# A change to a kernel

A Trainium2 kernel in raw Bass. Each change is traced through the code before it is run; then its result is given, and at the end why.

## The inputs

From the reference program:

~~~python
D_MODEL = 1024
BATCH = 1
SEQ = 256
DEPTH = 2
GRID_W = 64
ROPE_THETA = 10000.0
BLK = 128
N_BRANCH = 4
HEAD_DIM = 64
BRANCH_W = 512
LN_EPS = 1e-5
NEG_INF = -1e30
SWA_HEADS = 8
SWA_KV_HEADS = 2
SWA_WINDOW = 128
MLA_HEADS = 8
MLA_Q_RANK = 384
MLA_KV_RANK = 256
MLA_NOPE = 64
MLA_ROPE = 32
MLA_V = 64
DIFF_HEADS = 4
DIFF_QK = 64
DIFF_V = 128
NAT_HEADS = 8
NAT_KR_MAX = 8
NAT_KC = 16
PEER_HEADS = 8
PEER_NKEYS = 128
PEER_EXPERTS = PEER_NKEYS * PEER_NKEYS
PEER_DKEY = 256
PEER_TOPK = 16
PEER_TOK_BLK = 128
DN_ALPHA = (2 * DEPTH) ** 0.25
DN_BETA = (8 * DEPTH) ** -0.25
IN_WIDTHS = (
    SWA_HEADS * HEAD_DIM, SWA_KV_HEADS * HEAD_DIM, SWA_KV_HEADS * HEAD_DIM,
    MLA_Q_RANK, MLA_KV_RANK, MLA_ROPE,
    DIFF_HEADS * 2 * DIFF_QK, DIFF_HEADS * 2 * DIFF_QK, DIFF_HEADS * DIFF_V,
    NAT_HEADS * HEAD_DIM, NAT_HEADS * HEAD_DIM, NAT_HEADS * HEAD_DIM,
)
IN_SPLITS = tuple(int(v) for v in np.cumsum(IN_WIDTHS)[:-1])
D_IN = int(sum(IN_WIDTHS))
D_FF = 2816
def setup_inputs(seed=0):
    out = dict(first_inputs(seed))
    for name, value in second_inputs(seed + 1).items():
        if name != "x":
            out[name + "_2"] = value
    return out
def setup_inputs(seed=0):
    import zlib
    import numpy as np
    out = dict(_drawn_inputs(seed))
    spreads = {}
    factors = {'ada_b': 4.914,
     'swa_sink': 8.0,
     'mla_q_norm': 8.0,
     'mla_q_up': 7.953,
     'mla_kv_norm': 8.0,
     'mla_kv_up': 3.57,
     'diff_lambda_q1': 8.0,
     'diff_lambda_k1': 8.0,
     'diff_lambda_q2': 8.0,
     'diff_lambda_k2': 8.0,
     'diff_subln': 8.0,
     'nat_rpb': 8.0,
     'w_gate': 2.84,
     'ada_b_2': 3.763,
     'norm_mix_2': 8.0,
     'norm_ffn_2': 6.911,
     'gdn_norm_2': 8.0,
     'pool_scale_2': 2.851,
     'att_q_norm_2': 8.0,
     'att_k_norm_2': 8.0,
     'ffn_conv_b_2': 24.926}
    for name, (base, spread) in spreads.items():
        noise = np.random.default_rng([zlib.crc32(name.encode()), seed]).standard_normal(out[name].shape)
        drawn = base * np.exp(spread * noise) if base else spread * noise
        out[name] = jnp.asarray(drawn.astype(out[name].dtype))
    for name, factor in factors.items():
        out[name] = (out[name] * factor).astype(out[name].dtype)
    return out
~~~

## The kernel

This version passes the check below. Parts that the changes do not touch are left out, as marked.

~~~python
import itertools
import math
from contextlib import ExitStack, contextmanager
import concourse.bass as bass
from concourse import mybir
F32 = mybir.dt.float32
U32 = mybir.dt.uint32
FR = mybir.dt.float32r
ACT = mybir.ActivationFunctionType
ALU = mybir.AluOpType
AX = mybir.AxisListType
REDUCE = bass.bass_isa.ReduceOp
P = 128
D = 1024
T = 256
TB = T // P
KD = D // P
DEPTH = 2
NEG = -1e30
LN_EPS = 1e-5
RMS_EPS = 1e-6
# ... lines 22 to 31 left out
class Chain:
    def __init__(self, engine, sem, base=0):
        self.engine, self.sem, self.base, self.n = engine, sem, base, 0
# ... lines 35 to 38 left out
class Stage:
    def __init__(self, nc, name, stack):
        self.nc, self.name, self.stack, self.sems = nc, name, stack, []
    def sb(self, name, shape, dt=F32):
        return self.stack.enter_context(self.nc.sbuf_tensor(f"{self.name}_{name}", shape, dt))
    def ps(self, name, shape, dt=F32):
        return self.stack.enter_context(self.nc.psum_tensor(f"{self.name}_{name}", shape, dt))
    def sem(self, name):
        s = self.stack.enter_context(self.nc.semaphore(f"{self.name}_{name}"))
        self.sems.append(s)
        return s
@contextmanager
def stage(nc, name):
    with ExitStack() as stack:
        s = Stage(nc, name, stack)
        yield s
        for sem in s.sems:
            nc.gpsimd.sem_clear(sem)
        nc.all_engine_barrier()
def row_of(dram_row):
    return dram_row.partition_broadcast(P)
def rows_first(w):
    return w.rearrange("(k p) n -> p k n", p=P)
class Ahead:
    def __init__(self, nc, stack, name, shapes, slots, sources=None, tiles=None, side="left"):
        self.sources = sources
        def tile(n, shape):
            return stack.enter_context(nc.sbuf_tensor(f"{name}_{n}", shape, F32, side=side))
        self.tiles = tiles or [[tile(f"w{j}_{u}", shape) for j, shape in enumerate(shapes)] for u in range(slots)]
        self.loaded = [stack.enter_context(nc.semaphore(f"{name}_loaded{u}")) for u in range(slots)]
        self.slots, self.adds = slots, 16 * len(shapes)
# ... lines 70 to 72 left out
    def load(self, sync, n, slot, sources):
        for tile, src in zip(self.tiles[slot], sources(n)):
            sync.dma_start(tile[:], src).then_inc(self.loaded[slot], 16)
class Room:
    def __init__(self, memory):
        self.memory, self.at = memory, 0
    def tile(self, *sizes):
        n = math.prod(sizes)
        flat = self.memory[:, self.at:self.at + n]
        self.at += n
        names = "abcd"[:len(sizes)]
        return flat.rearrange(f"p ({' '.join(names)}) -> p {' '.join(names)}", **dict(zip(names, sizes))) if len(sizes) > 1 else flat
class Parts:
    def __init__(self, nc, stack, name, shape):
        self.hi = stack.enter_context(nc.sbuf_tensor(f"{name}_hi", shape, FR))
        self.lo = stack.enter_context(nc.sbuf_tensor(f"{name}_lo", shape, FR))
    def write_hi(self, act, at, value):
        return act.activation(self.hi[at], value, ACT.Copy)
    def write_lo(self, dve, at, value):
        return dve.tensor_tensor(self.lo[at], value, self.hi[at].bitcast(F32), ALU.subtract)
class SharedParts(Parts):
    def __init__(self, hi, lo):
        self.hi, self.lo = hi, lo
# ... lines 96 to 99 left out
class Pieces:
    K = 4
    def __init__(self, s, pre, name, NW):
        self.pre = pre
        s.sems += pre.loaded
        self.parts = [Parts(s.nc, s.stack, f"{s.name}_{name}{v}", [P, self.K, NW]) for v in range(2)]
        self.hi_done, self.split, self.used = s.sem(name + "_hi_done"), s.sem(name + "_split"), s.sem(name + "_used")
    def load(self, sync, q, slot):
        sync.wait_ge(self.split, q - (self.pre.slots - 1))
        self.pre.load(sync, q, slot, self.pre.sources)
    def hi(self, act, q, slot, v, loads):
        act.wait_ge(self.pre.loaded[slot], loads * 16)
        act.wait_ge(self.used, q + 1)
        self.parts[v].write_hi(act, slice(None), self.pre.tiles[slot][0][:]).then_inc(self.hi_done, 1)
    def lo(self, dve, q, slot, v, loads):
# ... lines 115 to 227 stand in the diff
        self.silu, self.ada_w, self.ada_b, self.mods = silu, ada_w, ada_b, mods
        self.w = room.tile(2, 2, self.CW)
        self.bias = room.tile(self.CW)
        self.acc = room.tile(self.CW)
        self.total = self.w[:, 0, 0]
        self.w_in = [s.sem("mod_w_in0"), s.sem("mod_w_in1")]
        self.ready, self.added, self.summed = s.sem("mod_ready"), s.sem("mod_added"), s.sem("mod_summed")
        self.bias_in, self.stored = s.sem("mod_bias_in"), s.sem("mod_stored")
        self.begun = s.sem("mod_begun")
    def begin_vector(self, dve):
        dve.memset(self.bias[:], 0.0).then_inc(self.ready, 1)
        dve.sem_inc(self.added, 1)
    def begin_pool(self, pool):
        pool.sem_inc(self.summed, 1)
    def begin_act(self, act):
        act.sem_inc(self.stored, 16)
    def load(self, sync, unit, m, col, q):
        at = bass.ds(col, self.CW)
        if q == 0:
            sync.wait_ge(self.ready, 1)
            sync.wait_ge(self.added, unit * KD + 1)
            sync.wait_ge(self.stored, unit * 16 + 16)
            sync.dma_start(self.bias[0:1], self.ada_b[m].unsqueeze(0)[:, at]).then_inc(self.bias_in, 16)
# ... lines 251 to 271 left out
MIX_COLS, FFN_COLS = 0, 3 * D
MIX_GATE, FFN_GATE = 2 * D, 5 * D
def stay_awake(pe, out, left, right, times):
    for _ in range(times):
        pe.matmul(out, left, right, start=True, stop=True)
class TurnedNorm:
    def __init__(self, s, g, x, row, gain_cols, uP, uT, u, banks):
        self.g, self.x, self.row, self.gain_cols, self.rms = g, x, row, gain_cols, gain_cols is not None
        self.uP, self.uT, self.u = uP, uT, u
        self.ps = banks.rearrange("p b h (k t) -> p b (h k) t", k=KD // 2)
        self.st = s.sb("norm_st", [P, TB, 2, 6])
        self.mv = s.sb("norm_mv", [P, TB, 2])
        self.sd = s.sb("norm_sd", [P, TB, 1])
        self.rstd = s.sb("norm_rstd", [P, TB, 1])
        self.minus = s.sb("norm_minus", [P, 1])
        self.gain = s.sb("norm_gain", [P, KD])
        self.scale = s.sb("norm_scale", [P, KD])
        self.rows = s.sb("norm_rows", [2 * KD, P])
        self.cols = s.sb("norm_cols", [P, 2 * KD])
        self.row_in, self.gain_in, self.row_turned, self.cols_done = (s.sem("norm_row_in"), s.sem("norm_gain_in"),
                                                                      s.sem("norm_row_turned"), s.sem("norm_cols_done"))
        self.stats_done, self.root_done, self.rstd_done = s.sem("norm_stats_done"), s.sem("norm_root_done"), s.sem("norm_rstd_done")
        self.u_done = [s.sem(f"norm_u_done{b}") for b in range(TB)]
        self.turned, self.uT_vector, self.uT_act, self.hi_done = (s.sem("norm_turned"), s.sem("norm_uT_vector"),
                                                                  s.sem("norm_uT_act"), s.sem("norm_hi_done"))
    def load(self, sync):
        sync.dma_start(self.rows[:], self.row.rearrange("(k p) -> k p", p=P)).then_inc(self.row_in, 16)
        if self.rms:
            sync.dma_start(self.gain[:], self.gain_cols).then_inc(self.gain_in, 16)
# ... lines 301 to 308 stand in the diff
                mm = pe.transpose(self.ps[:, b, k], self.u[:, b, k * P:(k + 1) * P], self.g.ident[:])
            mm.then_inc(self.turned, 1)
    def columns(self, dve, link):
        dve.wait_ge(self.row_turned, 1)
        link(dve.tensor_copy(self.cols[:], self.ps[:, 0, 0, 0:2 * KD]))
        link(dve.tensor_scalar_add(self.scale[:], self.cols[:, KD:2 * KD], 1.0))
        if self.rms:
            dve.wait_ge(self.gain_in, 16)
            link(dve.tensor_tensor(self.scale[:], self.scale[:], self.gain[:], ALU.mult))
        dve.sem_inc(self.cols_done, 1)
    def stats(self, dve, link, b):
        x, sd = self.x, self.sd[:, b]
        if self.rms:
            dve.tensor_tensor_reduce(out=self.u[:, b], in0=x[:, b], in1=x[:, b], scale=1.0 / D, scalar=RMS_EPS,
                                     op0=ALU.mult, op1=ALU.add, accum_out=sd).then_inc(self.stats_done, 1)
        else:
# ... lines 325 to 327 left out
            dve.tensor_scalar_add(sd, self.mv[:, b, 1:2], LN_EPS).then_inc(self.stats_done, 1)
    def root(self, act, b):
        act.wait_ge(self.stats_done, b + 1)
        act.activation(self.sd[:, b], self.sd[:, b], ACT.Sqrt).then_inc(self.root_done, 1)
    def first_factors(self, dve, link):
# ... lines 333 to 338 left out
    def first_rows(self, act):
        act.wait_ge(self.rstd_done, 1)
        act.activation(self.u[:, 0], self.x[:, 0], ACT.Identity, bias=0.0 if self.rms else self.minus[:],
                       scale=self.rstd[:, 0]).then_inc(self.u_done[0], 1)
    def second_rows(self, dve, link):
        dve.wait_ge(self.root_done, 2)
        link(dve.reciprocal(self.rstd[:, 1], self.sd[:, 1]))
        for h in range(2):
# ... lines 347 to 352 left out
            ins.then_inc(self.u_done[1], 1)
    def half_on_vector(self, dve, b):
        dve.wait_ge(self.turned, 2 * b + 1)
        for k in range(0, 4):
            ins = dve.tensor_scalar(self.uT[:, k, b * P:(b + 1) * P], self.ps[:, b, k], self.scale[:, k:k + 1], self.cols[:, k:k + 1],
                                    ALU.mult, ALU.add)
        ins.then_inc(self.uT_vector, 1)
    def half_on_act(self, act, b):
        act.wait_ge(self.turned, 2 * b + 2)
        act.wait_ge(self.cols_done, 1)
        for k in range(4, KD):
            ins = act.activation(self.uT[:, k, b * P:(b + 1) * P], self.ps[:, b, k], ACT.Identity, bias=self.cols[:, k:k + 1],
                                 scale=self.scale[:, k:k + 1])
        ins.then_inc(self.uT_act, 1)
    def high(self, act, b):
        for h, done in enumerate((self.uT_vector, self.uT_act)):
            act.wait_ge(done, b + 1)
            at = (slice(None), slice(h * 4, h * 4 + 4), slice(b * P, (b + 1) * P))
            self.uP.write_hi(act, at, self.uT[at]).then_inc(self.hi_done, 1)
    def low(self, dve, b):
        for h in range(2):
# ... lines 374 to 471 stand in the diff
        pe.wait_ge(ready, b + 1)
        for c0 in range(0, chunks, 4):
            for c in range(c0, min(c0 + 4, chunks)):
                mm = pe.transpose(ps[:, bank, (c - c0) * P:(c - c0 + 1) * P], src[:, b, c * P:(c + 1) * P], ident[:])
            mm.then_inc(turned, 1)
            bank += 1
def turn_out(act, ps, dst, chunk0, chunks, turned, done=None, first=0):
    bank = first
    for b in range(TB):
        for c0 in range(0, chunks, 4):
            n = min(4, chunks - c0)
            act.wait_ge(turned, bank - first + 1)
# ... lines 484 to 488 left out
def weight_pieces(w, NW):
    cols = rows_first(w)
# ... lines 491 to 500 left out
def project_and_prepare(nc, name, g, xP, pre, proj, scratch, qsw, q_gain, kv_gain, q_up, kv_up, mq, mkv, kcat, rope64, rope32):
    NW, HALVES, CHUNKS = IN_W, 2, len(IN_ORDER)
# ... lines 503 to 506 left out
    with stage(nc, name) as s:
        pieces = Pieces(s, pre, "piece", NW)
        gain = s.sb("gain", [P, Q_RANK + KV_RANK])
# ... lines 510 to 514 left out
        sd = s.sb("sd", [P, TB, 2])
        rstd = s.sb("rstd", [P, TB, 2])
        ps = s.ps("ps", [P, 2, TB, 512])
# ... lines 518 to 521 left out
        gain_in, tab_in = s.sem("gain_in"), s.sem("tab_in")
        link_v, sums_done, root_done = s.sem("link_v"), s.sem("sums_done"), s.sem("root_done")
        cn_done, turned, cnT_done = s.sem("cn_done"), s.sem("turned"), s.sem("cnT_done")
# ... lines 525 to 688 left out
    STEPS = [(k, h) for k in KINDS for h in (range(0, 8, 2) if k == "mla" else range(4))]
# ... lines 690 to 750 left out
        mask_in, bias_in, row_in = s.sem("mask_in"), s.sem("bias_in"), s.sem("row_in")
        link_v, link_d, lam_sum, lam_exp, bias_done = (s.sem("link_v"), s.sem("link_d"), s.sem("lam_sum"),
                                                       s.sem("lam_exp"), s.sem("bias_done"))
        turned, qkT_done, qk_done = s.sem("turned"), s.sem("qkT_done"), s.sem("qk_done")
# ... lines 755 to 1037 left out
    CW, QUARTERS = 512, 4
    def __init__(self, s, units, silu, ada_w, ada_b, row_out, first):
        self.units, self.silu, self.first, self.row_out = units, silu, first, row_out
        self.cols, self.bias_row = rows_first(ada_w), ada_b.unsqueeze(0)
        self.w = s.sb("mod_w", [P, self.QUARTERS, 2, self.CW])
        self.bias = s.sb("mod_bias", [P, 2, self.CW])
        self.acc = s.sb("mod_acc", [P, 2, self.CW])
        self.total = s.sb("mod_total", [P, 2, self.CW])
        self.w_in = [s.sem(f"mod_w_in{q}") for q in range(self.QUARTERS)]
        self.bias_in = [s.sem(f"mod_bias_in{v}") for v in range(2)]
        self.ready, self.added, self.summed = s.sem("mod_ready"), s.sem("mod_added"), s.sem("mod_summed")
        self.begun = s.sem("mod_begun")
        self.stored = [s.sem(f"mod_stored{v}") for v in range(2)]
    def at(self, n):
        return slice(self.first + n * self.CW, self.first + (n + 1) * self.CW)
    def begin_vector(self, dve):
        dve.memset(self.bias[:], 0.0).then_inc(self.ready, 1)
# ... lines 1055 to 1063 left out
        acc = self.acc[:, n % 2]
# ... lines 1065 to 1084 left out
    def end_sync(self, sync):
        for v in range(2):
            sync.wait_ge(self.stored[v], 16 * ((self.units + 1 - v) // 2))
# ... lines 1088 to 1090 left out
    HK = Pieces.K // 2
    STEPS = D // NW * NB
    with stage(nc, name) as s:
        pieces = Pieces(s, pre, "piece", NW)
        work = MergeModulation(s, *mod)
        sig = s.sb("sig", [P, 2, TB, NW])
        part = s.sb("part", [P, TB, NW])
        ps_g = s.ps("ps_g", [P, 2, TB, NW])
        ps_b = s.ps("ps_b", [P, 2, TB, NW])
        sig_done, added, link_v = s.sem("sig_done"), s.sem("added"), s.sem("link_v")
# ... lines 1101 to 1137 left out
            def _(pool):
                for n in range(work.units):
                    work.sum(pool, n)
# ... lines 1141 to 1191 left out
    def __init__(self, s, x, y, gate_row, g_row, b_row, room=None):
        self.x, self.y, self.rows = x, y, (g_row, b_row)
        self.gate_row, self.gate_in = gate_row, s.sem("gate_in")
        room = room or Room(s.sb("rows", [P, (3 + TB) * D])[:])
        self.gate, self.g, self.b, self.r = room.tile(D), room.tile(D), room.tile(D), room.tile(TB, D)
        self.st = s.sb("st", [P, TB, 2, 6])
        self.mv = s.sb("mv", [P, TB, 2])
        self.sd = s.sb("sd", [P, TB, 1])
        self.rows_in, self.stats_done, self.root_done = s.sem("rows_in"), s.sem("stats_done"), s.sem("root_done")
    def load(self, sync):
        sync.dma_start(self.gate[:], row_of(self.gate_row)).then_inc(self.gate_in, 16)
        sync.dma_start(self.g[:], row_of(self.rows[0])).then_inc(self.rows_in, 16)
        sync.dma_start(self.b[:], row_of(self.rows[1])).then_inc(self.rows_in, 16)
    def root(self, act, b):
        act.wait_ge(self.stats_done, b + 1)
        act.activation(self.sd[:, b], self.sd[:, b], ACT.Sqrt).then_inc(self.root_done, 1)
    def weigh(self, dve, link, b, h):
        at = slice(h * 512, (h + 1) * 512)
# ... lines 1210 to 1212 left out
        link(dve.scalar_tensor_tensor(out=r, in0=self.x[:, b, at], scalar=DN_ALPHA, in1=r, op0=ALU.mult, op1=ALU.add))
# ... lines 1214 to 1219 left out
        link(dve.scalar_tensor_tensor(out=self.r[:, b], in0=self.r[:, b], scalar=self.mv[:, b, 0:1], in1=self.g[:],
                                      op0=ALU.subtract, op1=ALU.mult))
# ... lines 1222 to 1224 left out
        link(dve.scalar_tensor_tensor(out=self.x[:, b], in0=self.r[:, b], scalar=self.sd[:, b], in1=self.b[:],
                                      op0=ALU.mult, op1=ALU.add))
class GatedSum:
    def __init__(self, s, x, y, gate_row):
        self.x, self.y, self.gate_row = x, y, gate_row
        self.t = s.sb("t", [P, TB, D])
        self.gate = s.sb("gate", [P, D])
        self.gate_in = s.sem("gate_in")
    def load(self, sync):
        sync.dma_start(self.gate[:], row_of(self.gate_row)).then_inc(self.gate_in, 16)
    def weigh(self, dve, link, b, h):
        at = slice(h * 512, (h + 1) * 512)
# ... lines 1237 to 1243 left out
def turn_project_norm(nc, name, g, src, pre, x, gate_row, ln_rows, row, gain_cols, uP, uT, ahead, room=None, spare=None):
# ... lines 1245 to 1253 left out
        parts = [parts_of(q) for q in range(NQ)]
        hi_done, split = s.sem("hi_done"), s.sem("split")
# ... lines 1256 to 1259 left out
        norm = TurnedNorm(s, g, x, row, gain_cols, uP, uT, res.r if ln_rows else res.t, ps_t[:])
        turned, src_hi, src_done = s.sem("turned"), s.sem("src_hi"), s.sem("src_done")
        link_v, y_done = s.sem("link_v"), s.sem("y_done")
        with nc.Block() as block:
            @block.sync
            def _(sync):
                res.load(sync)
                norm.load(sync)
                for first in ahead:
                    first(sync)
# ... lines 1270 to 1366 left out
    WIDE, NARROW = 4, 4
# ... lines 1368 to 1393 left out
        row = s.sb("row", [P, 2, GRP, NKEYS])
        col = s.sb("col", [P, 2, GRP, NKEYS])
# ... lines 1396 to 1399 left out
        ps = s.ps("ps", [P, TB, 512])
# ... lines 1401 to 1405 left out
        link_v, shifted, exp_done, slots_done, turned = (s.sem("link_v"), s.sem("shifted"), s.sem("exp_done"),
                                                         s.sem("slots_done"), s.sem("turned"))
# ... lines 1408 to 1620 left out
    HK = KD // 2
    with stage(nc, name) as s:
        pre = Ahead(nc, s.stack, name, [[P, KD, P]], RING, sources, [[kept[:, j * IN_RING // RING:(j + 1) * IN_RING // RING].rearrange("p n t -> p (n t)").rearrange("p (k c) -> p k c", k=KD)] for j in range(RING)])
# ... lines 1624 to 1638 left out
        work = SpreadModulation(s, Room(kept[:, IN_RING:].rearrange("p n t -> p (n t)")), silu, *ada, mods)
# ... lines 1640 to 1644 left out
        assert sum(count for _, _, count in spread) == ROUNDS and TILES == ROUNDS * ROUND and RING == 2 and EARLY % RING == 0
# ... lines 1646 to 1717 left out
            def _(pool):
                def step(h, u, loads, unit, m, col):
                    if m is not None and u == 4:
                        work.sum(pool, unit)
                work.begin_pool(pool)
                rounds(pool, step)
# ... lines 1724 to 1813 left out
            uT = s.sb("uT", [P, KD, T])
        res = Residual(s, x, y, gate_row, *ln_rows)
        ps = s.ps("ps", [P, TB, 2, 4 * P])
        norm = TurnedNorm(s, g, x, row, gain_cols, uP, uT, res.r, ps[:])
        link_v = s.sem("link_v")
        with nc.Block() as block:
            @block.sync
            def _(sync):
                res.load(sync)
                norm.load(sync)
                for first in ahead:
                    first(sync)
            @block.tensor
            def _(pe):
                norm.turn_rows(pe)
                for b in range(TB):
                    norm.turn(pe, b)
                stay_awake(pe, y[:, 0, 0:T], g.ident[:], x[:, 0, 0:T], 7)
# ... lines 1832 to 1867 left out
    def __init__(self, nc, stack, name, wanted):
        self.tile = {n: stack.enter_context(nc.sbuf_tensor(f"{name}_{n}", shape, F32)) for n, (shape, src) in wanted.items()}
        self.sources = {n: src for n, (shape, src) in wanted.items()}
        self.loaded, self.all = stack.enter_context(nc.semaphore(f"{name}_loaded")), 16 * len(wanted)
# ... lines 1872 to 1886 left out
        ones = s.sb("ones", [P, P])
# ... lines 1888 to 1903 left out
        link_v, link_a, sq_done, n_done, root_done = s.sem("link_v"), s.sem("link_a"), s.sem("sq_done"), s.sem("n_done"), s.sem("root_done")
# ... lines 1905 to 2144 left out
            def _(sync):
                for first in ahead:
                    first(sync)
# ... lines 2148 to 2375 left out
            def _(sync):
                for q in range(pre.slots, CHUNKS * HALVES):
                    sync.wait_ge(pieces.split, q - (pre.slots - 1))
                    pre.load(sync, divmod(q, HALVES), q % pre.slots, pre.sources)
# ... lines 2380 to 2487 left out
            def _(pool):
                pool.wait_ge(in_, 32)
                for h in range(ATT_H):
                    if h >= 2:
                        pool.wait_ge(stt_done, h - 1)
                    pool.tensor_scalar(bias[:, h % 2], bias0[:], slope[:, h:h + 1], 1.0, ALU.mult, ALU.mult).then_inc(bias_done, 1)
# ... lines 2494 to 2599 left out
def conv_ffn(nc, name, g, hP, pre, pre_d, taps_d, bias_d, x, gate_row, following=None):
# ... lines 2601 to 2605 left out
    with stage(nc, name) as s:
# ... lines 2607 to 2646 left out
        with nc.Block() as block:
# ... lines 2648 to 2651 left out
                def load(n, slot):
                    sync.wait_ge(up_split, n * 2 + (2 - 2 * RING))
                    pre.load(sync, n, slot, pre.sources)
                    sync.wait_ge(down_split, n * 2 + (2 - 2 * RING))
                    pre_d.load(sync, n, slot, pre_d.sources)
# ... lines 2657 to 2695 left out
            def _(act):
# ... lines 2697 to 2701 left out
                def silu(n, slot, loads):
# ... lines 2703 to 2706 left out
                    act.activation(si[:, slot % 2], cv[:, slot % 2], ACT.Silu,
                                   bias=bias[:, bass.ds(n, 1)]).then_inc(silu_done, 1)
# ... lines 2709 to 2730 left out
            def _(dve):
# ... lines 2732 to 2770 left out
                for b in range(TB):
                    for h in range(2):
                        res.weigh(dve, link, b, h)
                    if norm:
                        norm.stats(dve, link, b)
                    if norm and b == 0:
                        norm.columns(dve, link)
                        norm.first_factors(dve, link)
                if norm:
                    norm.half_on_vector(dve, 0)
                    norm.second_rows(dve, link)
                    norm.low(dve, 0)
                    norm.half_on_vector(dve, 1)
# ... lines 2784 to 2798 stand in the diff
        with nc.Block() as block:
            @block.sync
            def _(sync):
                sync.dma_start(out.rearrange("a (b p) d -> p (a b) d", p=P), x[:]).then_inc(stored, 16)
                sync.wait_ge(stored, 16)
def first_mixer(nc, g, a, l, x, uP, mod, start, following):
    with ExitStack() as stack:
        merged = stack.enter_context(nc.sbuf_tensor(f"merged{l}", [P, TB, D], F32))
        with ExitStack() as middle:
            outP = Parts(nc, middle, f"branchT{l}", [P, 16, T])
            w_gate, w_branch = ([a[n][l][j] for j in range(4)] for n in ("w_gate", "w_branch"))
            turns = middle.enter_context(nc.sbuf_tensor(f"turns{l}", [P, MergeWeights.PER * Pieces.K * MergeWeights.NW], F32))
# ... lines 2811 to 2813 left out
            with ExitStack() as inner:
                def tile(name, shape):
                    return inner.enter_context(nc.sbuf_tensor(f"{name}{l}", shape, F32))
                proj = tile("proj", [P, TB, D_IN])
                room = Room(turns[:])
                qsw = room.tile(TB, 512)
                mq = room.tile(TB, MLA_H * MLA_QK)
                mkv = room.tile(TB, MLA_H * 2 * NOPE)
                kcat = room.tile(TB, MLA_H, MLA_QK)
# ... lines 2823 to 2829 stand in the diff
                attend(nc, f"attend{l}", g, proj, qsw, mq, mkv, kcat, tile("branches", [P, TB, 2048]), (a["k_swa_mask"], a["k_nat_mask"]),
                       a["nat_rpb"][l], a["swa_sink"][l],
                       [a[f"diff_lambda_{n}"][l] for n in ("q1", "k1", "q2", "k2")], a["k_lam"][l],
                       a["diff_subln"][l], outP, merge_w.first)
            out_w = out_weights(nc, middle, f"mix_out{l}", a["w_out"][l])
            merge_branches(nc, f"merge{l}", uP, outP, merge_w, merged, mod, out_w.first)
            turn_project_norm(nc, f"mix_out{l}", g, merged, out_w, x, a["mods"][l][MIX_GATE:MIX_GATE + D],
                              (a["ln1_g"][l], a["ln1_b"][l]), *following(), Room(turns[:]), outP)
def expert_layer(nc, g, a, l, x, uP, spread, mod, start, summing):
    with ExitStack() as stack:
# ... lines 2840 to 2843 left out
        def following():
            uT = choice.enter_context(nc.sbuf_tensor(f"choice_uT{l}", [P, KD, T], F32, side="right"))
# ... lines 2846 to 2850 left out
        uT, wq = chosen_from
        slotT = stack.enter_context(nc.sbuf_tensor(f"slotT{l}", [P, 3, T], F32))
        with ExitStack() as inner:
            kept = inner.enter_context(nc.sbuf_tensor(f"kept{l}", [P, EARLY, T], F32))
            table = inner.enter_context(nc.sbuf_tensor(f"gate_table{l}", [P, NKEYS, T], F32))
# ... lines 2856 to 2860 left out
            room = Room(table[:].rearrange("p n t -> p (n t)"))
# ... lines 2862 to 2868 left out
def even_mixer(nc, g, a, x, uP, start, gate_row, following):
    with ExitStack() as stack:
        out = stack.enter_context(nc.sbuf_tensor("even_out", [P, TB, D], F32))
        out_w = out_weights(nc, stack, "even_proj", a["ev_w_out_2"][0])
        with ExitStack() as inner:
            def tile(name, shape):
                return inner.enter_context(nc.sbuf_tensor(name, shape, F32))
# ... lines 2876 to 2880 left out
            rows = Rows(nc, inner, "delta_rows", {"tri": ([P, P], a["k_tri"]), "mask": ([P, 15, P], a["k_gdn"]),
# ... lines 2882 to 2884 left out
            with ExitStack() as early:
                uT = early.enter_context(nc.sbuf_tensor("even_uT", [P, KD, T], F32))
# ... lines 2887 to 2896 left out
def odd_mixer(nc, g, a, x, uP, pre, ring, gate_row, following):
    with ExitStack() as stack:
        out = stack.enter_context(nc.sbuf_tensor("odd_out", [P, TB, D], F32))
        out_w = out_weights(nc, stack, "odd_proj", a["od_w_out_2"][0])
        with ExitStack() as inner:
            proj = inner.enter_context(nc.sbuf_tensor("qkv", [P, TB, 3 * ATT_G * D], F32))
# ... lines 2903 to 2908 left out
def two_blocks(nc, a, out):
    g = Shared()
    a["mods"] = nc.dram_tensor("modulations", (2 * DEPTH, 6 * D), F32, kind="Internal").ap()
    spreads = ([(0, FFN_GATE, 2), (1, 0, 12), (3, 0, 4)], [(2, 0, 12), (3, 2 * D + 1536, 5), (None, 0, 1)])
    with ExitStack() as stack:
        def sb(name, shape):
            return stack.enter_context(nc.sbuf_tensor(name, shape, F32))
        g.ident = sb("ident", [P, P])
        g.iota = sb("iota", [P, NKEYS])
# ... lines 2918 to 2932 stand in the diff
                residual_norm_turn(nc, f"ffn_out{done}", g, x, y, a["mods"][done][FFN_GATE:FFN_GATE + D],
                                   (a["ln2_g"][done], a["ln2_b"][done]), row, gain_cols, uP, uT, ahead)
                summing.close()
            mod = (units, g.silu[:, of // 2], a["ada_w_all"][of], a["ada_b_all"][of], a["mods"][of], 2 * D)
            y = expert_layer(nc, g, a, l, x, uP, spreads[l], mod, start, summing)
        rows = [a["mods"][DEPTH + i] for i in range(2)]
        lists, rings = ExitStack(), ExitStack()
        def feed_forward(i):
            ups = Ahead(nc, rings, f"up_{i}", [[P, KD, 2, P]], 4, lambda n: [a["ffn_w_up_2"][i][n]], side="right")
# ... lines 2942 to 2967 left out
def shape_constants():
# ... lines 2969 to 2991 left out
    return {
        "k_ident": np.eye(128, dtype=f),
        "k_iota": np.tile(a.astype(f), (128, 1)),
# ... lines 2995 to 3060 left out
~~~

## The check

Each version is built for the chip and then run in the instruction-level simulator with its race detector on. The run must end, and the outputs must be finite and agree with the reference within bounds. A version can fail by a data race, a semaphore race, a deadlock, NaN or inf, wrong values, a read of memory that it has not written, or a refusal by the build. The simulator fills memory that was never written with NaN and refuses most reads of bytes that still belong to an earlier tile.

## Change 1, to the kernel above

~~~diff
--- before.py
+++ after.py
@@ -115,113 +115,6 @@
         dve.wait_ge(self.hi_done, q + 1)
         dve.wait_ge(self.pre.loaded[slot], loads * 16)
         self.parts[v].write_lo(dve, slice(None), self.pre.tiles[slot][0][:]).then_inc(self.split, 1)
-class NextModulation:
-    def __init__(self, s, steps, parts, silu, ada_w, ada_b, row_out, first=0, width=6 * D):
-        self.STEPS, self.PARTS, self.CW = steps, parts, width // (steps * parts)
-        self.FIRST, self.BANKS = first, width // 512
-        self.dram = None, rows_first(ada_w), ada_b.unsqueeze(0), row_out
-        self.act8 = silu
-        self.w = s.sb("mod_w", [P, self.PARTS, KD, self.CW])
-        self.bias = s.sb("mod_bias", [P, self.PARTS, self.CW])
-        self.acc = s.sb("mod_acc", [P, width])
-        self.ones = s.sb("mod_ones", [P, 1])
-        self.ready = s.sem("mod_ready")
-        self.w_in = [s.sem(f"mod_w_in{u}") for u in range(self.PARTS)]
-        self.used, self.link = s.sem("mod_used"), s.sem("mod_link")
-        self.row_ps, self.row_done = s.sem("mod_row_ps"), s.sem("mod_row_done")
-        self.stored = [s.sem(f"mod_stored{v}") for v in range(2)]
-        self.row = s.sb("mod_row", [1, 2, 512])
-    def begin_vector(self, dve):
-        dve.memset(self.ones[:], 1.0)
-        dve.memset(self.bias[:], 0.0).then_inc(self.ready, 1)
-        dve.sem_inc(self.used, self.PARTS)
-    def load(self, sync, n):
-        for u in range(self.PARTS):
-            self.load_part(sync, n, u)
-    def load_part(self, sync, n, u):
-        col = n * (self.PARTS * self.CW) + (self.FIRST + u * self.CW)
-        sync.wait_ge(self.used, n * self.PARTS + (u + 1))
-        if isinstance(n, int) and n == 0 and u == 0:
-            sync.wait_ge(self.ready, 1)
-        sync.dma_start(self.w[:, u], self.dram[1][:, :, bass.ds(col, self.CW)]).then_inc(self.w_in[u], 16)
-        sync.dma_start(self.bias[0:1, u], self.dram[2][:, bass.ds(col, self.CW)]).then_inc(self.w_in[u], 16)
-    def accumulate_pair(self, dve, n, u):
-        base = (n * self.PARTS + u) * KD
-        for k in range(KD):
-            for v in range(2):
-                if k == 0:
-                    dve.wait_ge(self.w_in[u + v], n * 32 + 32)
-                else:
-                    dve.wait_ge(self.link, base + (2 * k - 1 + v))
-                dst = self.acc[:, bass.ds((n * self.PARTS + (u + v)) * self.CW, self.CW)]
-                dve.scalar_tensor_tensor(out=dst, in0=self.w[:, u + v, k], scalar=self.act8[:, k:k + 1],
-                                         in1=self.bias[:, u + v] if k == 0 else dst, op0=ALU.mult,
-                                         op1=ALU.add).then_inc(self.link, 1)
-        dve.wait_ge(self.link, base + 2 * KD)
-        dve.sem_inc(self.used, 2)
-    def accumulate_part(self, dve, n, u):
-        for k in range(KD):
-            self.accumulate_chunk(dve, n, u, k)
-        self.close_part(dve, n, u)
-    def accumulate_chunk(self, dve, n, u, k):
-        part = n * self.PARTS + u
-        dst = self.acc[:, bass.ds(part * self.CW, self.CW)]
-        if k == 0:
-            dve.wait_ge(self.w_in[u], n * 32 + 32)
-        else:
-            dve.wait_ge(self.link, part * KD + k)
-        dve.scalar_tensor_tensor(out=dst, in0=self.w[:, u, k], scalar=self.act8[:, k:k + 1],
-                                 in1=self.bias[:, u] if k == 0 else dst, op0=ALU.mult, op1=ALU.add).then_inc(self.link, 1)
-    def close_part(self, dve, n, u):
-        dve.wait_ge(self.link, n * (self.PARTS * KD) + (u + 1) * KD)
-        dve.sem_inc(self.used, 1)
-    def end_tensor(self, pe, banks):
-        for j in range(self.BANKS):
-            pe.wait_ge(self.used, self.PARTS + -(-(j + 1) * 512 // self.CW))
-            if j >= len(banks):
-                pe.wait_ge(self.row_done, j - len(banks) + 1)
-            pe.matmul(banks[j % len(banks)][0:1, 0:512], self.ones[:], self.acc[:, j * 512:(j + 1) * 512],
-                      start=True, stop=True).then_inc(self.row_ps, 1)
-    def end_act(self, act, banks):
-        for j in range(self.BANKS):
-            act.wait_ge(self.row_ps, j + 1)
-            if j >= 2:
-                act.wait_ge(self.stored[j % 2], 16 * (j // 2))
-            act.activation(self.row[:, j % 2], banks[j % len(banks)][0:1, 0:512], ACT.Copy).then_inc(self.row_done, 1)
-    def end_sync(self, sync):
-        for j in range(self.BANKS):
-            sync.wait_ge(self.row_done, j + 1)
-            sync.dma_start(self.dram[3].unsqueeze(0)[:, self.FIRST + j * 512:self.FIRST + (j + 1) * 512], self.row[:, j % 2]).then_inc(self.stored[j % 2], 16)
-        for v in range(2):
-            sync.wait_ge(self.stored[v], 16 * ((self.BANKS + 1 - v) // 2))
-def first_modulation(nc, name, g, c_all, ada_w, ada_b, row_out):
-    with stage(nc, name) as s:
-        c16 = s.sb("c16", [P, 2, KD])
-        work = NextModulation(s, 1, 4, g.silu[:, 0], ada_w, ada_b, row_out, 0, 2 * D)
-        ps = s.ps("ps", [P, 4, 512])
-        banks = [ps[:, j] for j in range(4)]
-        c_in, silu_done = s.sem("c_in"), s.sem("silu_done")
-        with nc.Block() as block:
-            @block.sync
-            def _(sync):
-                sync.dma_start(c16[:, 0], c_all[0]).then_inc(c_in, 16)
-                sync.dma_start(c16[:, 1], c_all[2]).then_inc(c_in, 16)
-                work.load(sync, 0)
-                work.end_sync(sync)
-            @block.scalar
-            def _(act):
-                act.wait_ge(c_in, 32)
-                act.activation(g.silu[:], c16[:], ACT.Silu).then_inc(silu_done, 1)
-                work.end_act(act, banks)
-            @block.vector
-            def _(dve):
-                work.begin_vector(dve)
-                dve.wait_ge(silu_done, 1)
-                for u in range(0, work.PARTS, 2):
-                    work.accumulate_pair(dve, 0, u)
-            @block.tensor
-            def _(pe):
-                work.end_tensor(pe, banks)
 class SpreadModulation:
     CW = 512
     def __init__(self, s, room, silu, ada_w, ada_b, mods):
@@ -301,8 +194,9 @@
     def turn_rows(self, pe):
         pe.wait_ge(self.row_in, 16)
         pe.transpose(self.ps[:, 0, 0, 0:2 * KD], self.rows[:], self.g.ident[0:2 * KD, 0:2 * KD]).then_inc(self.row_turned, 1)
-    def turn(self, pe, b):
-        pe.wait_ge(self.cols_done, 1)
+    def turn(self, pe, b, after_columns=True):
+        if after_columns:
+            pe.wait_ge(self.cols_done, 1)
         for h in range(2):
             pe.wait_ge(self.u_done[b], h + 1 if b else 1)
             for k in range(h * 4, h * 4 + 4):
@@ -374,98 +268,123 @@
             dve.wait_ge(self.hi_done, 2 * b + h + 1)
             at = (slice(None), slice(h * 4, h * 4 + 4), slice(b * P, (b + 1) * P))
             self.uP.write_lo(dve, at, self.uT[at])
-def norm_turn(nc, name, g, x, row, gain_cols, uP, uT=None, ahead=()):
-    rms = gain_cols is not None
+def first_norm(nc, name, g, consts, c_all, x_in, ada_w, ada_b, x, uP, memory, ahead):
+    WIDE, SLIM, HK = 512, 256, KD // 2
+    SLIMS = D // SLIM
     with stage(nc, name) as s:
-        if uT is None:
-            uT = s.sb("uT", [P, KD, T])
-        uT_done, hi_done = s.sem("uT_done"), s.sem("hi_done")
+        c16 = s.sb("c16", [P, 2, KD])
+        room = Room(memory[0])
+        slim = [room.tile(KD, SLIM) for _ in range(SLIMS)]
+        wide = [Room(memory[1]).tile(KD, WIDE), s.sb("wide", [P, KD, WIDE])[:]]
+        acc = s.sb("acc", [P, 2, WIDE])
+        ones = s.sb("ones", [P, 1])
+        bias = s.sb("bias", [2 * KD, P])
         u = s.sb("u", [P, TB, D])
-        st = s.sb("st", [P, TB, 2, 6])
-        mv = s.sb("mv", [P, TB, 2])
-        sd = s.sb("sd", [P, TB, 1])
-        rstd = s.sb("rstd", [P, TB, 1])
-        gain = s.sb("gain", [P, KD])
-        scale = s.sb("scale", [P, KD])
-        rows = s.sb("rows", [2 * KD, P])
-        cols = s.sb("cols", [P, 2 * KD])
-        ps = s.ps("ps", [P, KD // 2, 2, T])
-        ps_m = s.ps("ps_m", [P, 512])
-        link_v, stats_done, root_done = s.sem("link_v"), s.sem("stats_done"), s.sem("root_done")
-        u_done, turned, gain_in, cols_done = s.sem("u_done"), s.sem("turned"), s.sem("gain_in"), s.sem("cols_done")
-        row_in, row_turned = s.sem("row_in"), s.sem("row_turned")
-        turned_used = s.sem("turned_used")
+        ps = s.ps("ps", [P, TB, 2, 4 * P])
+        ps_c = s.ps("ps_c", [P, 512])
+        norm = TurnedNorm(s, g, x, None, None, uP, s.sb("uT", [P, KD, T]), u, ps[:])
+        c_in, ident_in, iota_in, bias_in, x_in_done = s.sem("c_in"), s.sem("ident_in"), s.sem("iota_in"), s.sem("bias_in"), s.sem("x_in")
+        slim_in = [s.sem(f"slim_in{j}") for j in range(SLIMS)]
+        wide_in = [s.sem(f"wide_in{j}") for j in range(4)]
+        silu_done, ones_done, acc_done, link_v = s.sem("silu_done"), s.sem("ones_done"), s.sem("acc_done"), s.sem("link_v")
+        bias_turned, sums_done = s.sem("bias_turned"), s.sem("sums_done")
+        w = rows_first(ada_w)
         with nc.Block() as block:
             @block.sync
             def _(sync):
-                sync.dma_start(rows[:], row.rearrange("(k p) -> k p", p=P)).then_inc(row_in, 16)
-                if rms:
-                    sync.dma_start(gain[:], gain_cols).then_inc(gain_in, 16)
+                def load_wide(j):
+                    v, h = divmod(j, 2)
+                    at = slice(h * HK, (h + 1) * HK)
+                    sync.dma_start(wide[v][:, at], w[:, at, v * WIDE:(v + 1) * WIDE]).then_inc(wide_in[j], 16)
+                sync.dma_start(c16[:, 0], c_all[0]).then_inc(c_in, 16)
+                sync.dma_start(c16[:, 1], c_all[2]).then_inc(c_in, 16)
+                for j in range(SLIMS):
+                    load_wide(j)
+                    sync.dma_start(slim[j], w[:, :, D + j * SLIM:D + (j + 1) * SLIM]).then_inc(slim_in[j], 16)
                 for first in ahead:
                     first(sync)
+                sync.dma_start(g.iota[:], consts[1]).then_inc(iota_in, 16)
+                sync.wait_ge(iota_in, 16)
+            @block.tensor
+            def _(pe):
+                def slim_products(j):
+                    pe.wait_ge(slim_in[j], 16)
+                    for c in range(SLIM // P):
+                        at = KD + j * (SLIM // P) + c
+                        for k in range(KD):
+                            mm = pe.matmul(ps_c[:, at:at + 1], slim[j][:, k, c * P:(c + 1) * P], g.silu[:, 0, k:k + 1],
+                                           start=k == 0, stop=k == KD - 1)
+                    return mm
+                def wide_sums(v):
+                    pe.wait_ge(acc_done, v + 1)
+                    for c in range(WIDE // P):
+                        at = v * (WIDE // P) + c
+                        mm = pe.matmul(ps_c[:, at:at + 1], acc[:, v, c * P:(c + 1) * P], ones[:], start=True, stop=True)
+                    return mm
+                pe.wait_ge(ident_in, 16)
+                pe.wait_ge(bias_in, 16)
+                pe.transpose(ps_c[:, 2 * KD:4 * KD], bias[:], g.ident[0:2 * KD, 0:2 * KD]).then_inc(bias_turned, 1)
+                pe.wait_ge(silu_done, 1)
+                pe.wait_ge(ones_done, 1)
+                slim_products(0)
+                slim_products(1)
+                norm.turn(pe, 0, False)
+                wide_sums(0)
+                slim_products(2)
+                norm.turn(pe, 1, False)
+                slim_products(3)
+                wide_sums(1).then_inc(sums_done, 1)
+                stay_awake(pe, ps_c[:, T:2 * T], g.ident[:], x[:, 0, 0:T], 7)
+            @block.scalar
+            def _(act):
+                act.dma_start(g.ident[:], consts[0]).then_inc(ident_in, 16)
+                act.dma_start(bias[:], ada_b[0:2 * D].rearrange("(k p) -> k p", p=P)).then_inc(bias_in, 16)
+                act.dma_start(x[:], x_in).then_inc(x_in_done, 16)
+                act.wait_ge(c_in, 32)
+                act.activation(g.silu[:], c16[:], ACT.Silu).then_inc(silu_done, 1)
+                norm.root(act, 0)
+                norm.first_rows(act)
+                norm.root(act, 1)
+                norm.half_on_act(act, 0)
+                norm.high(act, 0)
+                norm.half_on_act(act, 1)
+                norm.high(act, 1)
             @block.vector
             def _(dve):
                 link = Chain(dve, link_v)
+                def add_up(j):
+                    v, h = divmod(j, 2)
+                    dve.wait_ge(wide_in[j], 16)
+                    for k in range(h * HK, (h + 1) * HK):
+                        scalar = g.silu[:, 0, k:k + 1]
+                        if k == 0:
+                            link(dve.tensor_scalar(acc[:, v], wide[v][:, k], scalar, None, ALU.mult))
+                        else:
+                            link(dve.scalar_tensor_tensor(out=acc[:, v], in0=wide[v][:, k], scalar=scalar, in1=acc[:, v],
+                                                          op0=ALU.mult, op1=ALU.add))
+                    if h:
+                        dve.sem_inc(acc_done, 1)
+                dve.memset(ones[:], 1.0).then_inc(ones_done, 1)
+                dve.wait_ge(silu_done, 1)
+                add_up(0)
+                dve.wait_ge(x_in_done, 16)
+                norm.stats(dve, link, 0)
+                add_up(1)
+                norm.stats(dve, link, 1)
+                norm.first_factors(dve, link)
+                add_up(2)
+                norm.second_rows(dve, link)
+                add_up(3)
+                dve.wait_ge(bias_turned, 1)
+                dve.wait_ge(sums_done, 1)
+                link(dve.tensor_copy(norm.cols[:], ps_c[:, 2 * KD:4 * KD]))
+                link(dve.tensor_tensor(norm.cols[:], norm.cols[:], ps_c[:, 0:2 * KD], ALU.add))
+                link(dve.tensor_scalar_add(norm.scale[:], norm.cols[:, KD:2 * KD], 1.0))
+                dve.sem_inc(norm.cols_done, 1)
                 for b in range(TB):
-                    if not rms:
-                        for h in range(2):
-                            link(dve.bn_stats(st[:, b, h, :], x[:, b, h * 512:(h + 1) * 512]))
-                        link(dve.bn_aggr(mv[:, b, :], st[:, b].rearrange("p a b -> p (a b)")))
-                        dve.tensor_scalar_add(sd[:, b, :], mv[:, b, 1:2], LN_EPS).then_inc(stats_done, 1)
-                    else:
-                        dve.tensor_tensor_reduce(out=u[:, b], in0=x[:, b], in1=x[:, b], scale=1.0 / D,
-                                                 scalar=RMS_EPS, op0=ALU.mult, op1=ALU.add,
-                                                 accum_out=sd[:, b, :]).then_inc(stats_done, 1)
-                dve.wait_ge(row_turned, 1)
-                link(dve.tensor_copy(cols[:], ps_m[:, 0:2 * KD]))
-                link(dve.tensor_scalar_add(scale[:], cols[:, KD:2 * KD], 1.0))
-                if rms:
-                    dve.wait_ge(gain_in, 16)
-                    link(dve.tensor_tensor(scale[:], scale[:], gain[:], ALU.mult))
-                dve.sem_inc(cols_done, 1)
+                    norm.half_on_vector(dve, b)
                 for b in range(TB):
-                    dve.wait_ge(root_done, b + 1)
-                    link(dve.reciprocal(rstd[:, b, :], sd[:, b, :]))
-                    if not rms:
-                        dve.tensor_scalar(u[:, b], x[:, b], mv[:, b, 0:1], rstd[:, b, :], ALU.subtract,
-                                          ALU.mult).then_inc(u_done, 1)
-                    else:
-                        dve.tensor_scalar(u[:, b], x[:, b], rstd[:, b, :], None, ALU.mult).then_inc(u_done, 1)
-                for k in range(0, KD, 2):
-                    dve.wait_ge(turned, k // 2 + 1)
-                    dve.tensor_scalar(uT[:, k], ps[:, k // 2, 0], scale[:, k:k + 1], cols[:, k:k + 1],
-                                      ALU.mult, ALU.add).then_inc(turned_used, 1)
-                for h in range(2):
-                    dve.wait_ge(hi_done, h + 1)
-                    uP.write_lo(dve, (slice(None), slice(h * 4, h * 4 + 4)), uT[:, h * 4:h * 4 + 4])
-            @block.scalar
-            def _(act):
-                for b in range(TB):
-                    act.wait_ge(stats_done, b + 1)
-                    act.activation(sd[:, b, :], sd[:, b, :], ACT.Sqrt).then_inc(root_done, 1)
-                act.wait_ge(cols_done, 1)
-                for k in range(1, KD, 2):
-                    act.wait_ge(turned, k // 2 + 1)
-                    act.wait_ge(turned_used, k // 2 + 1)
-                    act.activation(uT[:, k], ps[:, k // 2, 1], ACT.Identity, bias=cols[:, k:k + 1],
-                                   scale=scale[:, k:k + 1]).then_inc(uT_done, 1)
-                    if k % 4 == 3:
-                        act.wait_ge(uT_done, k // 2 + 1)
-                        act.wait_ge(turned_used, k // 2 + 1)
-                        uP.write_hi(act, (slice(None), slice(k - 3, k + 1)), uT[:, k - 3:k + 1]).then_inc(hi_done, 1)
-            @block.tensor
-            def _(pe):
-                pe.wait_ge(row_in, 16)
-                pe.transpose(ps_m[:, 0:2 * KD], rows[:], g.ident[0:2 * KD, 0:2 * KD]).then_inc(row_turned, 1)
-                pe.wait_ge(u_done, 1)
-                for k in range(KD):
-                    pe.transpose(ps[:, k // 2, k % 2, 0:P], u[:, 0, k * P:(k + 1) * P], g.ident[:])
-                pe.wait_ge(u_done, 2)
-                for k in range(KD):
-                    mm = pe.transpose(ps[:, k // 2, k % 2, P:T], u[:, 1, k * P:(k + 1) * P], g.ident[:])
-                    if k % 2:
-                        mm.then_inc(turned, 1)
-                stay_awake(pe, ps_m[:, T:2 * T], g.ident[:], x[:, 0, 0:T], 7)
+                    norm.low(dve, b)
 def turn_in(pe, ps, src, chunks, ident, ready, turned, first=0):
     bank = first
     for b in range(TB):
@@ -2784,15 +2703,6 @@
                     norm.low(dve, 1)
 class Shared:
     pass
-def load_tiles(nc, name, pairs):
-    with stage(nc, name) as s:
-        loaded = s.sem("loaded")
-        with nc.Block() as block:
-            @block.sync
-            def _(sync):
-                for tile, dram in pairs:
-                    sync.dma_start(tile, dram).then_inc(loaded, 16)
-                sync.wait_ge(loaded, 16 * len(pairs))
 def store_output(nc, x, out):
     with stage(nc, "store") as s:
         stored = s.sem("stored")
@@ -2823,7 +2733,8 @@
                 with ExitStack() as first:
                     cols = weight_pieces(a["w_in"][l], IN_W)
                     pre = Ahead(nc, first, f"in{l}", [[P, Pieces.K, IN_W]], 4, lambda q: cols((IN_ORDER[q // 2], q % 2)))
-                    start(a["mods"][l][MIX_COLS:MIX_COLS + 2 * D], None, None, [pre.first])
+                    start(a["mods"][l][MIX_COLS:MIX_COLS + 2 * D], None, None, [pre.first],
+                          (proj[:].rearrange("p b n -> p (b n)"), turns[:]))
                     project_and_prepare(nc, f"in_proj{l}", g, uP, pre, proj, merged[:].rearrange("p b d -> p (b d)"), qsw,
                                         a["mla_q_norm"][l], a["mla_kv_norm"][l], a["mla_q_up"][l], a["mla_kv_up"][l],
                                         mq, mkv, kcat, a["k_rope64"], a["k_rope32"])
@@ -2918,15 +2829,14 @@
         g.silu = sb("silu", [P, 2, KD])
         x = sb("x", [P, TB, D])
         uP = Parts(nc, stack, "uP", [P, KD, T])
-        load_tiles(nc, "load", [(g.ident[:], a["k_ident"]), (g.iota[:], a["k_iota"]), (x[:], a["x"])])
-        first_modulation(nc, "mod0", g, a["c_all"], a["ada_w_all"][0], a["ada_b_all"][0], a["mods"][0])
         summing = ExitStack()
         y = None
         for l in range(DEPTH):
             of, units = ((0, 6), (3, 3))[l]
-            def start(row, gain_cols, uT, ahead):
+            def start(row, gain_cols, uT, ahead, memory):
                 if l == 0:
-                    norm_turn(nc, "mix_norm0", g, x, row, gain_cols, uP, uT, ahead=ahead)
+                    first_norm(nc, "mix_norm0", g, (a["k_ident"], a["k_iota"]), a["c_all"], a["x"], a["ada_w_all"][0],
+                               a["ada_b_all"][0], x, uP, memory, ahead)
                 else:
                     end_experts(l - 1, row, gain_cols, uT, ahead)
             def end_experts(done, row, gain_cols, uT, ahead):
~~~

### Trace

1. The diff, hunk by hunk.
- Hunk 1 removes `NextModulation` and `first_modulation`, with their `mod_*` tiles, semaphores and stage.
- Hunk 2 lets `turn` skip its wait on `cols_done`.
- Hunk 3 replaces `norm_turn` with `first_norm`: tiles `c16`, `slim`, `wide`, `acc`, `ones`, `bias`, `u`, `uT`; PSUM `ps` (4 banks) and `ps_c` (one bank, 512 fp32); new semaphores.
- Hunks 4 and 6 remove `load_tiles` and the calls to it and to `first_modulation`.
- Hunk 5 passes `proj` and `turns` as scratch; hunk 6 adds `memory` to `start`.

2. Who writes what the removed stages wrote? `g.ident` and `x` come from ACT's DMAs, `g.iota` from sync's, `g.silu` from the activation after `act.wait_ge(c_in, 32)`. PE waits `ident_in` and `bias_in`, DVE waits `x_in_done`, and sync waits `iota_in`. The two `c16` loads share a semaphore, but the wait is for the full 32. Row 0 of `mods`, columns 0 to 2D, no longer reaches DRAM; its printed reader was the old norm at l = 0, and `first_norm` does not take `row`. The other printed slices start at 2D or later.

3. Does the scratch fit? D_IN is 4512, so `proj` holds 9024 floats per partition; `slim` takes 4*8*256 = 8192. `wide[0]` takes 8*512 = 4096 in `turns`, which already gives `qsw` 1024, `mq` 1536, `mkv` 2048 and `kcat` 1536, 6144 in all. The four wide loads fill distinct halves, so no slot is reused. The stage itself grows by about 20 KiB; the total needs `IN_W`, which is not printed. `ps` is 8 KiB and `ps_c` 2 KiB, five banks of eight.

4. Are the products right? `slim_products(0)` writes columns 8 and 9, `slim_products(3)` 14 and 15; `wide_sums(0)` writes 0 to 3, `wide_sums(1)` 4 to 7. The bias transpose is [16,128] to [128,16] in columns 16 to 31. Shift columns 0:D and scale columns D:2D therefore meet chunks 0 to 7 and 8 to 15. In `add_up`, k = 0 starts `acc`, k = 1 to 7 add, and `ones` sums the partitions. The values close on `at = KD + j * (SLIM // P) + c`.

5. Does sharing one bank break the accumulation? `start=k == 0` clears the bank's written bits, by the Trainium skill's PSUM page, but not its data. Each group of eight runs to its stop before the next start, so no open group loses its bits. The finished columns stay.

6. Do the waits form a cycle? DVE runs `add_up(0)`, stats 0, `add_up(1)` (`acc_done` 1), stats 1, `first_factors`, `add_up(2)`, `second_rows`, `add_up(3)` (`acc_done` 2), then waits `sums_done`. PE needs `u_done[0]`, `acc_done` 1, `u_done[1]` up to 2, and `acc_done` 2, all given before that wait. ACT issues both roots and `first_rows` before it waits `cols_done`. The bodies of `first_factors` and `second_rows` are partly left out. No printed wait closes a loop.

7. Does skipping `cols_done` let `turn` overwrite anything? In `turn_rows`, which this stage does not call, the row transpose uses `self.ps[:, 0, 0, 0:2 * KD]`, bank 0 of `ps`. Here the columns live in `ps_c`, so `turn(pe, 0, False)` writes banks 0 and 1 and `turn(pe, 1, False)` banks 2 and 3, with no reader there yet. DVE then reads bank 2b after `turned` 2b+1, and ACT bank 2b+1 after 2b+2. The separate tile settles this.

8. Who touches `ps_c` after `sums_done`? PE issues `wide_sums(1).then_inc(sums_done, 1)` and directly after it `stay_awake(pe, ps_c[:, T:2 * T], ...)`, seven matmuls with no wait. DVE, released by `dve.wait_ge(sums_done, 1)`, runs `link(dve.tensor_copy(norm.cols[:], ps_c[:, 2 * KD:4 * KD]))` and then `tensor_tensor` on `ps_c[:, 0:2 * KD]`. Columns 256 to 511 are bytes 1024 to 2047; columns 0 to 31 are bytes 0 to 127. The bytes are disjoint. Is the bank? 512 fp32 is exactly one 2 KiB bank, and both sides span all 128 partitions, so every quadrant matches.

9. Does anything order those two? PE waits on nothing from DVE after `acc_done` 2, and `cols_done` is awaited only by ACT here. DVE waits for `wide_sums(1)`, not for the filler matmuls. The skill's PSUM page says that a TensorE write and a VectorE read in one bank and quadrant at once raise a collision even at disjoint columns. The seven 256-column matmuls start just as DVE is released, so overlap is the ordinary schedule.

10. Was it ordered before? The removed `norm_turn` also put the filler in `ps_m[:, T:2 * T]`, but PE first passed `pe.wait_ge(u_done, 2)`, and DVE gave that only after its linked copy of `ps_m`. It also made ACT wait on `turned_used` before reading the other half of a bank that DVE read, so that code kept banks apart. The new order loses this protection.

11. The tail: `half_on_vector` for both b, then `low`, wait on `turned` 1 and 3 and on `hi_done` 1 to 4; `high` gives those after `uT_vector` and `uT_act`. Reads of `x` by `stay_awake` follow `u_done`, which follows the load. Nothing further fails.

12. Weighing: the only fault found is the unordered use of the `ps_c` bank by the filler matmuls and DVE's two reads. It should appear on nearly every schedule, before any output. The doubt is whether the detector works by bank or by bytes. The forecast is a PSUM bank conflict.

Verdict before the run: it fails with a data race (chance of passing: 25 in 100).

### Result

The version failed with a data race.

~~~text
PsumBankConflict: PSUM bank conflict (core 0): DVE READ(mix_norm0_ps_c) and the earlier PE WRITE(mix_norm0_ps_c) both use PSUM bank 4, partitions 0-31, and nothing orders them: the earlier instruction is PE instruction #96 and engine DVE is only synchronized with PE instructions through #89.
Prior Instruction I-179 :  PE Matmult out=[dt.float32@mix_norm0_ps_c_set+256:[[512, 128], [1, 256]]] in=[dt.float32@x_set:[[2048, 128], [1, 256]], dt.float32@ident_set:[[128, 128], [1, 128]]] start_tensor_calc=True stop_tensor_calc=True tile_size=(128, 128) tile_position=(0, 0) 
Current Instruction I-283 : DVE TensorCopy wait:S[mix_norm0_sums_done]>=1 out=[dt.float32@mix_norm0_norm_cols_set:[[16, 128], [1, 16]]] in=[dt.float32@mix_norm0_ps_c_set+16:[[512, 128], [1, 16]]]  update:S[mix_norm0_link_v]++1
~~~

## Trying a fix

Steps 8 and 9 found it. The prior I-179, PE #96, is the filler at `ps_c` offset 256. I-283 is DVE's copy at offset 16, ordered only through PE #89; both use bank 4. The filler needs a bank nobody reads, which keeps its place before `cols_done`.

~~~diff
--- before.py
+++ after.py
@@ -283,4 +283,5 @@
         ps = s.ps("ps", [P, TB, 2, 4 * P])
         ps_c = s.ps("ps_c", [P, 512])
+        ps_idle = s.ps("ps_idle", [P, 512])
         norm = TurnedNorm(s, g, x, None, None, uP, s.sb("uT", [P, KD, T]), u, ps[:])
         c_in, ident_in, iota_in, bias_in, x_in_done = s.sem("c_in"), s.sem("ident_in"), s.sem("iota_in"), s.sem("bias_in"), s.sem("x_in")
@@ -335,5 +336,5 @@
                 slim_products(3)
                 wide_sums(1).then_inc(sums_done, 1)
-                stay_awake(pe, ps_c[:, T:2 * T], g.ident[:], x[:, 0, 0:T], 7)
+                stay_awake(pe, ps_idle[:, 0:T], g.ident[:], x[:, 0, 0:T], 7)
             @block.scalar
             def _(act):
~~~

After `sums_done` no PE instruction touches `ps_c`, so both DVE reads are ordered behind its last writer. The new tile is one full 2 KiB bank and brings the stage to six banks of eight; nothing reads it, and no wait is added. The remaining risk is a fault that the conflict hid, in the left-out bodies of `first_factors` and `second_rows` or in later stages. The printed waits show none, so passing is likely. Chance of passing: 86 in 100.

The patched version passed the check.

The run confirms that the filler on `ps_c` was the only fault the check saw; the patched version was not run on a chip. The patch cures it: PE leaves the bank before DVE reads, and no order is added. It spends one PSUM bank. "The filler needs a bank nobody reads" is too strong: a PE wait on `cols_done` before the filler would also order it, provided that `link`, whose body is left out, waits for each read.

## Why change 1 failed

The deciding rule, from the Trainium skill's PSUM page, is that ordering between two engines is needed per bank and quadrant, not per byte. On a chip (not run) that page gives `PSUM_COLLISION`, status 1004, and mostly wrong data for the reader when the two overlap.

The trace in hindsight. The forecast before the run was right, and by the true cause. Steps 8 and 9 decided it and step 10 named the lost protection; all three hold. Recounted in step 3: `slim` takes 8192 floats of 9024 in `proj`, `wide[0]` 4096 in `turns`, whose later tiles take 6144, and PSUM five banks of eight.

Step 6 rested partly on left-out bodies, and step 3 left the space total open; the patched version, which differs only by `ps_idle`, settles both for the check. Step 12's doubt whether the detector works by bank or by bytes is settled by the message: by bank and partitions, since the columns were disjoint.

To carry over. When a change gives a reader a new semaphore to wait on, check what the producing engine issues after that increment. A filler matmul into other columns of the same PSUM bank and quadrant, like any access there by another engine, still needs an order against the reader.
